# A change to a kernel

A Trainium2 kernel in Tile. Each change is traced through the code before it is run; then its result is given, and at the end why.

## The inputs

From the reference program:

~~~python
D_MODEL = 2048
BATCH = 1
SEQ = 512
DEPTH = 1
DEC_BATCH = 8
DEC_SEQ = 4
PAST_LEN = 512
PAGE_SIZE = 128
N_META = 16
D_ATTN = D_MODEL // 2
HEAD_DIM = 128
N_HEADS = D_ATTN // HEAD_DIM
D_CONV = D_MODEL // 2
CONV_WIDTH = 3
Q_BLOCK = 128
RMS_EPS = 1e-6
SB_BIAS_INIT = -7.0
SPLIT_SIZES = (D_ATTN, D_ATTN, D_ATTN, D_ATTN, D_CONV, D_CONV, D_CONV, D_CONV, D_MODEL, D_MODEL)
IN_COLS = sum(SPLIT_SIZES)
kernel_name = "stickbreak_shortconv_parallel_hybrid_step"
_drawn_inputs = setup_inputs
def setup_inputs(seed: int = 0) -> dict:
    key = jax.random.key(seed)
    ks = jax.random.split(key, 20)
    n_pages = PAST_LEN // PAGE_SIZE
    n_used = DEC_BATCH * n_pages
    n_pool = n_used + (n_used + 3) // 4
    perm = jax.random.permutation(ks[0], n_pool)
    page_table = perm[:n_used].reshape(DEC_BATCH, n_pages).astype(jnp.int32)
    nrm = lambda k, s, sc: jax.random.normal(k, s, jnp.float32) * sc
    return {
        "x_prompt": nrm(ks[1], (BATCH, SEQ, D_MODEL), 1.0),
        "x_sample": nrm(ks[2], (DEC_BATCH, DEC_SEQ, D_MODEL), 1.0),
        "cache_k": nrm(ks[3], (DEPTH, n_pool, PAGE_SIZE, N_HEADS, HEAD_DIM), 1.0),
        "cache_v": nrm(ks[4], (DEPTH, n_pool, PAGE_SIZE, N_HEADS, HEAD_DIM), 1.0),
        "state_conv": nrm(ks[5], (DEPTH, DEC_BATCH, CONV_WIDTH - 1, D_CONV), 1.0),
        "page_table": page_table,
        "meta_tokens": nrm(ks[6], (N_META, D_MODEL), 1.0),
        "g_pre": 1.0 + nrm(ks[7], (DEPTH, D_MODEL), 0.02),
        "w_in": nrm(ks[8], (DEPTH, D_MODEL, IN_COLS), D_MODEL ** -0.5),
        "b_sb": SB_BIAS_INIT + nrm(ks[16], (DEPTH, N_HEADS), 0.1),
        "b_gate": nrm(ks[9], (DEPTH, 2 * D_MODEL), 0.02),
        "w_conv": nrm(ks[10], (DEPTH, CONV_WIDTH, D_CONV), CONV_WIDTH ** -0.5),
        "b_conv": nrm(ks[11], (DEPTH, D_CONV), 0.02),
        "w_pa": nrm(ks[12], (DEPTH, D_ATTN, D_MODEL), D_ATTN ** -0.5),
        "w_pc": nrm(ks[13], (DEPTH, D_CONV, D_MODEL), D_CONV ** -0.5),
        "w_out": nrm(ks[14], (DEPTH, D_MODEL, D_MODEL), D_MODEL ** -0.5),
        "g_post": 1.0 + nrm(ks[15], (DEPTH, D_MODEL), 0.02),
    }
def setup_inputs(seed=0):
    import zlib
    import numpy as np
    out = dict(_drawn_inputs(seed))
    spreads = {}
    factors = {'b_sb': 8.0, 'b_gate': 8.0, 'b_conv': 3.676, 'g_post': 3.875}
    for name, (base, spread) in spreads.items():
        noise = np.random.default_rng([zlib.crc32(name.encode()), seed]).standard_normal(out[name].shape)
        drawn = base * np.exp(spread * noise) if base else spread * noise
        out[name] = __import__('jax').numpy.asarray(drawn.astype(out[name].dtype))
    for name, factor in factors.items():
        out[name] = (out[name] * factor).astype(out[name].dtype)
    return out
~~~

## The kernel

This version passes the check below.

~~~python
from contextlib import ExitStack
import concourse.bass as bass
import concourse.tile as tile
from concourse import mybir
from concourse.masks import make_identity
from concourse._compat import with_exitstack
F32 = mybir.dt.float32
F32R = mybir.dt.float32r
I32 = mybir.dt.int32
AF = mybir.ActivationFunctionType
ALU = mybir.AluOpType
PSUM = bass.MemoryType.PSUM
DRAM = bass.MemoryType.DRAM
P = 128
D = 2048
KD = D // P
NMETA = 16
SEQ = 512
TP = NMETA + SEQ
DB, DT = 8, 4
TS = DB * DT
T = TP + TS
MID = 288
ALL = ((0, MID), (MID, T))
QRY = ((NMETA, MID), (MID, T))
CNV = ((NMETA - 2, MID), (MID, T))
TQ = T - NMETA
PQ = SEQ
TT = 112
NT = T // TT
H = 8
DA = 1024
NPG = 4
NPOOL = 40
EPS = 1e-6
LNEXP = "natural_log_exp_and_others"
SCALE = P ** -0.5
GATE_Q, GATE_K, GATE_V, GATE_GA = 0, 1024, 2048, 3072
COL_CB, COL_CC, COL_CH, COL_GC, COL_MA, COL_MC = 4096, 5120, 6144, 7168, 8192, 10240
@with_exitstack
def hybrid_step_kernel(
    ctx: ExitStack,
    tc: tile.TileContext,
    x_prompt, x_sample, cache_k, cache_v, state_conv, page_table, meta_tokens,
    g_pre, w_in, b_sb, b_gate, w_conv, b_conv, w_pa, w_pc, w_out, g_post,
    y_prompt, y_sample, k_prompt, v_prompt, conv_prompt, k_sample, v_sample, conv_sample,
):
    nc = tc.nc
    pe, act, dve, pool = nc.tensor, nc.scalar, nc.vector, nc.gpsimd
    xp = x_prompt[0]
    xs = x_sample.rearrange("b t d -> (b t) d")
    yp = y_prompt[0]
    ys = y_sample.rearrange("b t d -> (b t) d")
    win = w_in[0]
    wout = w_out[0]
    kc = cache_k[0].rearrange("n s h d -> n s (h d)")
    vc = cache_v[0].rearrange("n s h d -> n s (h d)")
    const = ctx.enter_context(tc.tile_pool(name="const", bufs=1))
    dram = ctx.enter_context(tc.tile_pool(name="dram", bufs=1, space=DRAM))
    wraw = ctx.enter_context(tc.tile_pool(name="wraw", bufs=3))
    whl = ctx.enter_context(tc.tile_pool(name="whl", bufs=4))
    tok = ctx.enter_context(tc.tile_pool(name="tok", bufs=1))
    ps = ctx.enter_context(tc.tile_pool(name="ps", bufs=1, space=PSUM))
    def mm_ps():
        return ps.tile([P, 512], F32, tag="mm", name="mm", bufs=3)
    def z_ps():
        return ps.tile([P, 512], F32, tag="z", name="z", bufs=3)
    def o_ps():
        return ps.tile([P, 512], F32, tag="o", name="o", bufs=1)
    def t_ps():
        return ps.tile([P, 512], F32, tag="t", name="tp", bufs=1)
    ident = const.tile([P, P], F32, name="ident")
    make_identity(nc, ident)
    eps_c = const.tile([P, 1], F32, name="eps_c")
    dve.memset(eps_c, EPS)
    zero_c = const.tile([P, 1], F32, name="zero_c")
    dve.memset(zero_c, 0.0)
    one_c = const.tile([P, 1], F32, name="one_c")
    dve.memset(one_c, 1.0)
    neg_one = const.tile([P, P], F32R, name="neg_one")
    dve.memset(neg_one.bitcast(F32), -1.0)
    neg_u = const.tile([P, P], F32R, name="neg_u")
    h_hi = tok.tile([P, KD, T], F32R, tag="A", name="h_hi")
    h_lo = tok.tile([P, KD, T], F32R, tag="B", name="h_lo")
    def load_x(xt, i, eng):
        lo, hi = i * TT, (i + 1) * TT
        if i == 0:
            eng.dma_start(xt[0:NMETA, :], meta_tokens)
            eng.dma_start(xt[NMETA:TT, :], xp[0:TT - NMETA, :])
        elif hi <= TP:
            eng.dma_start(xt, xp[lo - NMETA:hi - NMETA, :])
        else:
            n = TP - lo
            eng.dma_start(xt[0:n, :], xp[lo - NMETA:SEQ, :])
            eng.dma_start(xt[n:TT, :], xs)
    def rstd_of(out, ss, tmp, n):
        v, r, t = tmp[:n, 0:1], tmp[:n, 1:2], tmp[:n, 2:3]
        dve.tensor_scalar(out=v, in0=ss, scalar1=1.0 / D, scalar2=EPS, op0=ALU.mult, op1=ALU.add)
        act.activation(r, v, AF.Ln)
        act.activation(r, r, AF.Exp, scale=-0.5)
        dve.tensor_mul(t, r, r)
        dve.tensor_mul(t, t, v)
        dve.tensor_scalar(out=t, in0=t, scalar1=-0.5, scalar2=1.5, op0=ALU.mult, op1=ALU.add)
        dve.tensor_mul(out, r, t)
    stx = ExitStack()
    sp = stx.enter_context(tc.tile_pool(name="start", bufs=2))
    g_bc = sp.tile([TT, D], F32, name="g_bc", bufs=1)
    tri = sp.tile([P, P], F32, name="tri", bufs=1)
    dve.memset(tri, -1.0)
    pool.affine_select(out=tri, in_=tri, pattern=[[-1, P]], compare_op=ALU.is_ge,
                       fill=0.0, base=0, channel_multiplier=1)
    dve.tensor_copy(neg_u, tri)
    act.preload_act_table_set(LNEXP)
    start_ps = [z_ps, z_ps, o_ps, t_ps]
    def norm_tile(i):
        xt = sp.tile([TT, D], F32, name="xt", bufs=3)
        load_x(xt, i, nc.sync)
        if i == 0:
            act.dma_start(g_bc, g_pre.broadcast_to([TT, D]))
        ss = sp.tile([TT, 1], F32, name="ss", bufs=2)
        sq = sp.tile([TT, D], F32, name="sq", bufs=1)
        act.activation(sq, xt, AF.Square, accum_out=ss)
        rs = sp.tile([TT, 1], F32, name="rs", bufs=2)
        tmp = sp.tile([TT, 4], F32, name="rtmp", bufs=2)
        rstd_of(rs, ss, tmp, TT)
        hn = sp.tile([TT, D], F32, name="hn", bufs=2)
        for c in range(2):
            cs = slice(c * 1024, (c + 1) * 1024)
            dve.scalar_tensor_tensor(out=hn[:, cs], in0=xt[:, cs], scalar=rs, in1=g_bc[:, cs],
                                     op0=ALU.mult, op1=ALU.mult)
        for kq in range(4):
            pt = start_ps[kq]()
            pv = pt[:, :4 * TT].rearrange("p (k t) -> p k t", t=TT)
            for k in range(4):
                pe.transpose(out=pv[:, k, :], in_=hn[:, (4 * kq + k) * P:(4 * kq + k + 1) * P],
                             identity=ident[:TT, :TT])
            dst = (slice(None), slice(4 * kq, 4 * kq + 4), slice(i * TT, (i + 1) * TT))
            act.copy(h_hi[dst], pv)
            dve.tensor_sub(h_lo[dst], pv, h_hi.bitcast(F32)[dst])
    def weights(srcs):
        units = []
        for s in srcs:
            raw = wraw.tile([P, 8, P], F32, tag="raw", name="raw")
            nc.sync.dma_start(raw, s.rearrange("(k p) c -> p k c", p=P))
            hi = whl.tile([P, 8, P], F32R, tag="hi", name="whi")
            lo = whl.tile([P, 8, P], F32R, tag="lo", name="wlo")
            act.copy(hi, raw)
            dve.tensor_sub(lo, raw, hi.bitcast(F32))
            units.append((hi, lo))
        return units
    def gemm_into(outs, units, rhs, ranges):
        nk = 8 * len(units)
        for o, (t0, t1) in zip(outs, ranges):
            for k in range(nk):
                hi, lo = units[k // 8]
                whi, wlo = hi[:, k % 8, :], lo[:, k % 8, :]
                rh, rl = rhs(k)
                for n, (w, r) in enumerate(((whi, rh), (whi, rl), (wlo, rh))):
                    pe.matmul(o, lhsT=w, rhs=r[:, t0:t1],
                              start=(k == 0 and n == 0), stop=(k == nk - 1 and n == 2))
    def gemm(units, rhs, ranges):
        outs = [mm_ps()[:, :t1 - t0] for t0, t1 in ranges]
        gemm_into(outs, units, rhs, ranges)
        return outs
    def win_srcs(c):
        return [win[0:1024, c:c + P], win[1024:2048, c:c + P]]
    def h_rhs(k):
        return h_hi[:, k, :], h_lo[:, k, :]
    def proj(c, ranges):
        return gemm(weights(win_srcs(c)), h_rhs, ranges)
    def parts(outs, ranges, base=0):
        return [(o, slice(t0 - base, t1 - base)) for o, (t0, t1) in zip(outs, ranges)]
    for i in range(3):
        norm_tile(i)
    ga_w = [weights(win_srcs(GATE_GA + h * P)) for h in range(2)]
    ga_o = [[], []]
    def ga_half(n):
        for h in range(2):
            o = mm_ps()[:, :QRY[n][1] - QRY[n][0]]
            gemm_into([o], ga_w[h], h_rhs, (QRY[n],))
            ga_o[h].append(o)
    ga_half(0)
    for i in range(3, NT):
        norm_tile(i)
    ga_half(1)
    stx.close()
    bsb = const.tile([P, H], F32, name="bsb")
    bg = const.tile([P, 32], F32, name="bg")
    wcv = const.tile([P, 4, 8], F32, name="wcv")
    stc = const.tile([P, 8, 16], F32, name="stc")
    pt_i = const.tile([1, DB * NPG], I32, name="pt_i")
    pool.dma_start(bsb, b_sb.broadcast_to([P, H]))
    pool.dma_start(pt_i, page_table.rearrange("b p -> (b p)").unsqueeze(0))
    with tc.tile_pool(name="tbl", bufs=1) as tp:
        bg_n = tp.tile([32, P], F32, name="bg_n")
        pool.dma_start(bg_n, b_gate.rearrange("o (j p) -> (o j) p", p=P))
        wc_n = tp.tile([32, P], F32, name="wc_n")
        pool.dma_start(wc_n[0:24, :], w_conv.rearrange("o i (j p) -> (o i j) p", p=P))
        pool.dma_start(wc_n[24:32, :], b_conv.rearrange("o (j p) -> (o j) p", p=P))
        st_n = tp.tile([16, DA], F32, name="st_n")
        pool.dma_start(st_n, state_conv.rearrange("o b r c -> (o b r) c"))
        pt = t_ps()
        pe.transpose(out=pt[:, 0:32], in_=bg_n, identity=ident[:32, :32])
        pe.transpose(out=pt[:, 32:64], in_=wc_n, identity=ident[:32, :32])
        for i in range(8):
            pe.transpose(out=pt[:, 64 + 16 * i:80 + 16 * i], in_=st_n[:, i * P:(i + 1) * P],
                         identity=ident[:16, :16])
        act.copy(bg, pt[:, 0:32])
        act.copy(wcv.rearrange("p a b -> p (a b)"), pt[:, 32:64])
        act.copy(stc.rearrange("p a b -> p (a b)"), pt[:, 64:192])
    a_scr = dram.tile([H, P, PQ], F32, name="a_scr")
    gate_scr = dram.tile([KD, P, 2, TQ], F32, name="gate_scr")
    q_scr = dram.tile([TS, DA], F32, name="q_scr")
    z_new = const.tile([TS, DB, H, DT], F32, name="z_new")
    sg_s = const.tile([P, H, TS], F32, name="sg_s")
    a_s = const.tile([P, H, TS], F32, name="a_s")
    v_new = const.tile([TS, H, P], F32, name="v_new")
    def softplus_parts(e, l, r, t, src, bias, neg_bias=None):
        act.activation(e, src, AF.Abs, bias=bias)
        act.activation(e, e, AF.Exp, scale=-1.0)
        act.activation(l, e, AF.Ln, bias=one_c[:e.shape[0]])
        act.activation(r, src, AF.Relu, bias=bias)
        dve.tensor_scalar(out=t, in0=e, scalar1=1.0, scalar2=-1.0, op0=ALU.add, op1=ALU.add)
        dve.tensor_sub(t, e, t)
        dve.tensor_add(r, r, l)
        dve.tensor_add(r, r, t)
    gctx = ExitStack()
    gp = gctx.enter_context(tc.tile_pool(name="gates", bufs=2))
    hctx = ExitStack()
    hp = hctx.enter_context(tc.tile_pool(name="heads", bufs=2))
    def split_evac(hi, lo, raw_hi, raw_lo, scale=None):
        if scale is None:
            act.copy(hi, raw_hi)
            dve.tensor_sub(lo, raw_lo, hi.bitcast(F32))
        else:
            act.activation(hi, raw_hi, AF.Copy, scale=scale)
            dve.scalar_tensor_tensor(out=lo, in0=raw_lo, scalar=scale, in1=hi.bitcast(F32),
                                     op0=ALU.mult, op1=ALU.subtract)
    def natural(raw, nat, nat_s):
        pt = t_ps()
        for st in range(4):
            pe.transpose(out=pt[:, st * P:(st + 1) * P], in_=raw[:, st * P:(st + 1) * P], identity=ident)
        act.copy(nat[:, 0:4, :].rearrange("p a b -> p (a b)"), pt)
        pt = t_ps()
        pe.transpose(out=pt[0:16, 0:P], in_=raw[:, 512:TP], identity=ident)
        pe.transpose(out=pt[0:TS, P:2 * P], in_=raw[:, TP:T], identity=ident)
        dve.tensor_copy(nat[0:16, 4, :], pt[0:16, 0:P])
        dve.tensor_copy(nat_s, pt[0:TS, P:2 * P])
    def head(h):
        o = proj(GATE_K + h * P, ALL)
        kr = hp.tile([P, T], F32, name="raw", bufs=1)
        khi = hp.tile([P, T], F32R, name="khi")
        klo = hp.tile([P, T], F32R, name="klo")
        for ob, s in parts(o, ALL):
            act.copy(kr[:, s], ob)
            split_evac(khi[:, s], klo[:, s], kr[:, s], kr[:, s])
        kn = hp.tile([P, 5, P], F32, name="nat", bufs=1)
        ks = hp.tile([TS, P], F32, name="ks", bufs=1)
        natural(kr, kn, ks)
        for dst, dst_s, nat, nat_s in ((k_prompt, k_sample, kn, ks),):
            pool.dma_start(dst[0, 0, 0:512, h, :].rearrange("(a p) d -> p a d", p=P), nat[:, 0:4, :])
            pool.dma_start(dst[0, 0, 512:TP, h, :], nat[0:16, 4, :])
            pool.dma_start(dst_s[0, :, :, h, :].rearrange("b t d -> (b t) d"), nat_s)
        o = proj(GATE_V + h * P, ALL)
        vr = hp.tile([P, T], F32, name="raw", bufs=1)
        for ob, s in parts(o, ALL):
            act.copy(vr[:, s], ob)
        vn = hp.tile([P, 5, P], F32, name="nat", bufs=1)
        natural(vr, vn, v_new[:, h, :])
        vhi = hp.tile([P, 5, P], F32R, name="vhi")
        vlo = hp.tile([P, 5, P], F32R, name="vlo")
        split_evac(vhi[:, 0:4, :], vlo[:, 0:4, :], vn[:, 0:4, :], vn[:, 0:4, :])
        split_evac(vhi[0:16, 4, :], vlo[0:16, 4, :], vn[0:16, 4, :], vn[0:16, 4, :])
        pool.dma_start(v_prompt[0, 0, 0:512, h, :].rearrange("(a p) d -> p a d", p=P), vn[:, 0:4, :])
        pool.dma_start(v_prompt[0, 0, 512:TP, h, :], vn[0:16, 4, :])
        pool.dma_start(v_sample[0, :, :, h, :].rearrange("b t d -> (b t) d"), v_new[:, h, :])
        o = proj(GATE_Q + h * P, QRY)
        qhi = hp.tile([P, T], F32R, name="qhi")
        qlo = hp.tile([P, T], F32R, name="qlo")
        for ob, s in parts(o, QRY):
            split_evac(qhi[:, s], qlo[:, s], ob, ob, SCALE)
        qs = hp.tile([P, TS], F32, name="qs", bufs=1)
        act.activation(qs, o[1][:, TP - MID:T - MID], AF.Copy, scale=SCALE)
        pt = t_ps()
        pe.transpose(out=pt[0:TS, 0:P], in_=qs, identity=ident)
        qn = hp.tile([TS, P], F32, name="qn", bufs=1)
        act.copy(qn, pt[0:TS, 0:P])
        pool.dma_start(q_scr[:, h * P:(h + 1) * P], qn)
        zt = z_ps()
        zz = zt[0:TS, 0:TS]
        for n, (l, r) in enumerate(((khi, qhi), (khi, qlo), (klo, qhi))):
            pe.matmul(zz, lhsT=l[:, TP:T], rhs=r[:, TP:T], start=(n == 0), stop=(n == 2))
        act.activation(z_new[:, :, h, :], zz.rearrange("p (b t) -> p b t", t=DT), AF.Identity,
                       bias=bsb[0:TS, h:h + 1])
        b = bsb[:, h:h + 1]
        ar = hp.tile([P, PQ], F32, name="ar", bufs=1)
        for t0, t1 in ((NMETA, 256), (256, TP)):
            N = t1 - t0
            ot = o_ps()[:, :N]
            dve.memset(ot, 0.0)
            sts = [st for st in range(5) if st * P < t1]
            S = hp.tile([P, 272], F32, name="S", bufs=2)
            dve.memset(S, 0.0)
            shi = slo = None
            for st in reversed(sts):
                s0 = st * P
                m = min(P, TP - s0)
                ts = max(t0, s0)
                n = t1 - ts
                diag = s0 + m > ts
                zz = z_ps()[:m, :n]
                for i, (l, r) in enumerate(((khi, qhi), (khi, qlo), (klo, qhi))):
                    pe.matmul(zz, lhsT=l[:, s0:s0 + m], rhs=r[:, ts:t1], start=(i == 0), stop=(i == 2))
                def tl(name, dt=F32, bufs=2):
                    bufs = 3 if name in ("e", "hi", "lo") else 2
                    return hp.tile([P, 272], dt, name=name, bufs=bufs)[:m, :n]
                e, l, r, t = tl("e"), tl("l"), tl("r"), tl("t")
                softplus_parts(e, l, r, t, zz, b[:m])
                if diag:
                    w = min(s0 + m - ts, n)
                    pool.affine_select(out=r[:, :w], in_=r[:, :w], pattern=[[1, w]], compare_op=ALU.is_gt,
                                       fill=0.0, base=ts - s0, channel_multiplier=-1)
                rhi, rlo = tl("hi", F32R), tl("lo", F32R)
                split_evac(rhi, rlo, r, r)
                last = shi is None
                pe.matmul(zz, lhsT=neg_u[:m, :m], rhs=rhi, start=False, stop=False, skip_group_check=True)
                pe.matmul(zz, lhsT=neg_u[:m, :m], rhs=rlo, start=False, stop=last, skip_group_check=True)
                if not last:
                    pe.matmul(zz, lhsT=neg_one[:, :m], rhs=shi[:, ts - t0:N], start=False, stop=False,
                              skip_group_check=True)
                    pe.matmul(zz, lhsT=neg_one[:, :m], rhs=slo[:, ts - t0:N], start=False, stop=True,
                              skip_group_check=True)
                A = tl("e")
                act.activation(A, zz, AF.Exp, bias=b[:m])
                if diag:
                    pool.affine_select(out=A[:, :w], in_=A[:, :w], pattern=[[1, w]], compare_op=ALU.is_gt,
                                       fill=0.0, base=ts - s0, channel_multiplier=-1)
                ahi, alo = tl("hi", F32R), tl("lo", F32R)
                split_evac(ahi, alo, A, A)
                oz = ot[:, ts - t0:N]
                for i, (l, r2) in enumerate(((vhi, ahi), (vhi, alo), (vlo, ahi))):
                    pe.matmul(oz, lhsT=l[:m, st, :], rhs=r2, start=False, stop=(st == 0 and i == 2),
                              skip_group_check=True)
                if st > 0:
                    dve.tensor_add(S[:m, ts - t0:N], S[:m, ts - t0:N], r)
                    shi = hp.tile([P, 272], F32R, name="shi", bufs=2)
                    slo = hp.tile([P, 272], F32R, name="slo", bufs=2)
                    split_evac(shi[:, :N], slo[:, :N], S[:, :N], S[:, :N])
            dve.tensor_mul(ar[:, t0 - NMETA:t1 - NMETA], ot, sga[:, h, t0 - NMETA:t1 - NMETA])
        pool.dma_start(a_scr[h], ar)
    sga = hp.tile([P, H, TQ], F32, name="sga", bufs=1)
    for h in range(H):
        o = ga_o[h] if h < 2 else proj(GATE_GA + h * P, QRY)
        for ob, s in parts(o, QRY, NMETA):
            act.activation(sga[:, h, s], ob, AF.Silu)
    dve.tensor_copy(sg_s, sga[:, :, PQ:TQ])
    tc.keep_in_program_order(act.preload_act_table_set(LNEXP))
    for h in range(H):
        head(h)
    hctx.close()
    dctx = ExitStack()
    dp = dctx.enter_context(tc.tile_pool(name="dec", bufs=2, side="right"))
    z_all = dp.tile([P, NPG, DB, H, DT], F32, name="z_all", bufs=1)
    A_all = dp.tile([P, NPG, DB, H, DT], F32, name="A_all", bufs=1)
    d1ctx = ExitStack()
    d1 = d1ctx.enter_context(tc.tile_pool(name="dec1", bufs=2, side="right"))
    page_reg = {}
    def page_tile(cache, b, pg):
        i = b * NPG + pg
        if i not in page_reg:
            page_reg[i] = pool.value_load(pt_i[0:1, i:i + 1], min_val=0, max_val=NPOOL - 1)
        val = page_reg[i]
        t = dp.tile([P, DA], F32, tag="page", name="page", bufs=6)
        pool.dma_start(t, cache[bass.ds(val, 1)].rearrange("o s c -> (o s) c"))
        return t
    def decode_steps():
        bias = dp.tile([P, DB, H, DT], F32, name="dbias", bufs=1)
        dve.tensor_copy(bias, bsb.unsqueeze(1).unsqueeze(3).broadcast_to([P, DB, H, DT]))
        for b in range(DB):
            qb = []
            for tp_ in range(2):
                qt = d1.tile([P, 2, DA], F32, name="qb", bufs=3)
                r0 = b * DT + 2 * tp_
                pool.dma_start(qt, q_scr[r0:r0 + 2, :].rearrange("t c -> (t c)").unsqueeze(0).broadcast_to([P, 2 * DA])
                               .rearrange("p (t c) -> p t c", t=2))
                qb.append(qt)
            for pg in range(NPG):
                kt = page_tile(kc, b, pg)
                for t in range(2):
                    pr = d1.tile([P, DA], F32, name="pr", bufs=2)
                    dve.tensor_mul(pr, kt, qb[0][:, t, :])
                    for h in range(H):
                        junk = d1.tile([P, P], F32, name="junk", bufs=2)
                        act.activation(junk, pr[:, h * P:(h + 1) * P], AF.Copy, accum_out=z_all[:, pg, b, h, t:t + 1])
                for t in range(2, DT):
                    for h in range(H):
                        prod = d1.tile([P, P], F32, name="prod", bufs=4)
                        dve.tensor_tensor_reduce(
                            out=prod, in0=kt[:, h * P:(h + 1) * P], in1=qb[t // 2][:, t % 2, h * P:(h + 1) * P],
                            scale=1.0, scalar=0.0, op0=ALU.mult, op1=ALU.add,
                            accum_out=z_all[:, pg, b, h, t:t + 1])
                yield
        d1ctx.close()
        d2 = dctx.enter_context(tc.tile_pool(name="dec2", bufs=2, side="right"))
        BHT = DB * H * DT
        def flat(x):
            return x.rearrange("p b h t -> p (b h t)")
        def tl(name, bufs=2):
            return d2.tile([P, BHT], F32, name=name, bufs=bufs)
        e, l, t = tl("de"), tl("dl"), tl("dt")
        S = tl("dS", 1)
        dve.memset(S, 0.0)
        zn = flat(z_new)
        rn = S[:TS]
        softplus_parts(e[:TS], l[:TS], rn, t[:TS], zn, zero_c[:TS])
        def mask_new(x):
            x3 = x.rearrange("p (b h t) -> p b h t", b=DB, h=H)
            for fn in (0, 1):
                if fn == 0:
                    pool.affine_select(out=x3, in_=x3, pattern=[[DT, DB], [0, H], [1, DT]], compare_op=ALU.is_gt,
                                       fill=0.0, base=0, channel_multiplier=-1)
                else:
                    pool.affine_select(out=x3, in_=x3, pattern=[[-DT, DB], [0, H], [0, DT]], compare_op=ALU.is_ge,
                                       fill=0.0, base=0, channel_multiplier=1)
        mask_new(rn)
        pn = z_ps()[:TS, :BHT]
        pe.matmul(pn, lhsT=neg_u.bitcast(F32)[:TS, :TS], rhs=rn, start=True, stop=True)
        arg = tl("darg")
        dve.tensor_add(arg[:TS], pn, zn)
        A_new = d2.tile([TS, BHT], F32, name="A_new", bufs=1)
        act.activation(A_new, arg[:TS], AF.Exp)
        mask_new(A_new)
        yield
        for pg in reversed(range(NPG)):
            zb = tl("dzb")
            dve.tensor_add(zb, flat(z_all[:, pg]), flat(bias))
            e, l, t, r = tl("de"), tl("dl"), tl("dt"), tl("dr")
            softplus_parts(e, l, r, t, zb, zero_c)
            pz = z_ps()[:, :BHT]
            pe.matmul(pz, lhsT=neg_u.bitcast(F32), rhs=r, start=True, stop=False)
            pe.matmul(pz, lhsT=neg_one.bitcast(F32), rhs=S, start=False, stop=True)
            arg = tl("darg")
            dve.tensor_add(arg, pz, zb)
            act.activation(flat(A_all[:, pg]), arg, AF.Exp)
            if pg > 0:
                dve.tensor_add(S, S, r)
            yield
        An = A_new.rearrange("p (b x) -> p b x", b=DB)
        vflat = v_new.rearrange("p h d -> p (h d)")
        for g in range(2):
            po = [z_ps(), z_ps()]
            for pg in range(NPG + 1):
                if pg < NPG:
                    vts = [page_tile(vc, 4 * g + j, pg) for j in range(4)]
                for hf in range(2):
                    for j in range(4):
                        bb = 4 * g + j
                        cs = slice(hf * 512, (hf + 1) * 512)
                        if pg < NPG:
                            lhs = A_all[:, pg, bb].rearrange("p h t -> p (h t)")
                            rhs = vts[j][:, cs]
                        else:
                            lhs, rhs = An[:, bb, :], vflat[:, cs]
                        pe.matmul(po[hf][32 * j:32 * (j + 1), :], lhsT=lhs, rhs=rhs, start=(pg == 0),
                                  stop=(pg == NPG), tile_position=(0, 32 * j), skip_group_check=True)
                yield
            ob = d2.tile([P, DA], F32, name="ob", bufs=1)
            for hf in range(2):
                act.copy(ob[:, hf * 512:(hf + 1) * 512], po[hf])
            for hf in range(2):
                pt = t_ps()
                for hh in range(4):
                    h = 4 * hf + hh
                    pe.transpose(out=pt[:, hh * P:(hh + 1) * P], in_=ob[:, h * P:(h + 1) * P], identity=ident)
                for hh in range(4):
                    h = 4 * hf + hh
                    src = pt[:, hh * P:(hh + 1) * P].rearrange("p (j h t) -> p j h t", h=H, t=DT)[:, :, h, :]
                    cs = slice(16 * g, 16 * (g + 1))
                    dve.tensor_mul(a_s[:, h, cs].rearrange("p (j t) -> p j t", t=DT), src,
                                   sg_s[:, h, cs].rearrange("p (j t) -> p j t", t=DT))
            yield
    dec = decode_steps()
    def dec_step(n=1):
        for _ in range(n):
            if next(dec, "end") == "end":
                return False
        return True
    for j in range(KD):
        gt = gp.tile([P, 2, TQ], F32, name="gt")
        for w, c in ((0, COL_MA), (1, COL_MC)):
            o = proj(c + j * P, QRY)
            for ob, s in parts(o, QRY, NMETA):
                act.activation(gt[:, w, s], ob, AF.Sigmoid, bias=bg[:, KD * w + j:KD * w + j + 1])
            dec_step()
        pool.dma_start(gate_scr[j], gt)
    gctx.close()
    UP, US = PQ + 2, DB * (DT + 2)
    C0 = NMETA - 2
    dec_step()
    cctx = ExitStack()
    cp = cctx.enter_context(tc.tile_pool(name="conv", bufs=2))
    c_raw = cp.tile([P, 8, TQ], F32, name="c_raw", bufs=1)
    a_hl = None
    actx = ExitStack()
    for i in range(8):
        o = proj(COL_CC + i * P, CNV)
        cc = cp.tile([P, T - C0], F32, name="cc", bufs=1)
        for ob, s in parts(o, CNV, C0):
            act.copy(cc[:, s], ob)
        dec_step(2)
        o = proj(COL_CH + i * P, CNV)
        u = cp.tile([P, UP + US], F32, name="u", bufs=2)
        up = u[:, 0:UP]
        us = u[:, UP:].rearrange("p (b t) -> p b t", t=DT + 2)
        act.copy(us[:, :, 0:2], stc[:, i, :].rearrange("p (b r) -> p b r", r=2))
        dve.tensor_mul(up[:, 0:MID - C0], o[0], cc[:, 0:MID - C0])
        dve.tensor_mul(up[:, MID - C0:UP], o[1][:, 0:TP - MID], cc[:, MID - C0:UP])
        dve.tensor_mul(us[:, :, 2:], o[1][:, TP - MID:T - MID].rearrange("p (b t) -> p b t", t=DT),
                       cc[:, UP:].rearrange("p (b t) -> p b t", t=DT))
        dec_step(2)
        y = cp.tile([P, TQ], F32, name="y", bufs=1)
        for yv, uv, sl in ((y[:, 0:PQ], up, lambda q: (slice(None), slice(q, q + PQ))),
                           (y[:, PQ:TQ].rearrange("p (b t) -> p b t", t=DT), us,
                            lambda q: (slice(None), slice(None), slice(q, q + DT)))):
            dve.tensor_scalar(out=yv, in0=uv[sl(0)], scalar1=wcv[:, 0, i:i + 1], scalar2=wcv[:, 3, i:i + 1],
                              op0=ALU.mult, op1=ALU.add)
            for q in (1, 2):
                dve.scalar_tensor_tensor(out=yv, in0=uv[sl(q)], scalar=wcv[:, q, i:i + 1], in1=yv,
                                         op0=ALU.mult, op1=ALU.add)
        o = proj(COL_GC + i * P, QRY)
        gc = cp.tile([P, TQ], F32, name="gc", bufs=1)
        for ob, s in parts(o, QRY, NMETA):
            act.activation(gc[:, s], ob, AF.Silu)
        dec_step(2)
        dve.tensor_mul(gc, gc, y)
        o = proj(COL_CB + i * P, QRY)
        for ob, s in parts(o, QRY, NMETA):
            dve.tensor_mul(c_raw[:, i, s], ob, gc[:, s])
        lt = cp.tile([P, 18], F32, name="lt", bufs=1)
        act.copy(lt[:, 0:2], up[:, PQ:PQ + 2])
        act.copy(lt[:, 2:18].rearrange("p (b r) -> p b r", r=2), us[:, :, DT:DT + 2])
        pt = t_ps()
        pe.transpose(out=pt[0:18, 0:P], in_=lt, identity=ident)
        ln = cp.tile([18, P], F32, name="ln", bufs=2)
        act.copy(ln, pt[0:18, 0:P])
        pool.dma_start(conv_prompt[0, 0, :, i * P:(i + 1) * P], ln[0:2, :])
        pool.dma_start(conv_sample.rearrange("o b r c -> (o b r) c")[:, i * P:(i + 1) * P], ln[2:18, :])
        more = dec_step(2)
        if not more and a_hl is None:
            dctx.close()
            ap_ = actx.enter_context(tc.tile_pool(name="a_hl", bufs=1, side="right"))
            a_hl = ap_.tile([P, KD, TQ], F32R, tag="a", name="a_hl")
        if a_hl is not None and i >= 4:
            for k in range(2 * (i - 4), 2 * (i - 4) + 2):
                ar = cp.tile([P, TQ], F32, name="arl", bufs=2)
                pool.dma_start(ar[:, 0:PQ], a_scr[k])
                dve.tensor_copy(ar[:, PQ:TQ], a_s[:, k, :])
                split_evac(a_hl[:, k, :], a_hl[:, 8 + k, :], ar, ar)
    c_hl = tok.tile([P, KD, TQ], F32R, tag="A", name="c_hl")
    for k in range(8):
        split_evac(c_hl[:, k, :], c_hl[:, 8 + k, :], c_raw[:, k, :], c_raw[:, k, :])
    cctx.close()
    m1 = tok.tile([P, KD, TQ], F32R, tag="B", name="m1")
    m2p = actx.enter_context(tc.tile_pool(name="m2", bufs=1, side="right"))
    m2 = m2p.tile([P, KD, TQ], F32R, tag="m2", name="m2")
    QH = ((0, MID - NMETA), (MID - NMETA, TQ))
    with tc.tile_pool(name="merge", bufs=2) as mp:
        for j in range(KD):
            cs = slice(j * P, (j + 1) * P)
            gt = mp.tile([P, 2, TQ], F32, name="gt", bufs=2)
            pool.dma_start(gt, gate_scr[j])
            oa = gemm(weights([w_pa[0][:, cs]]), lambda k: (a_hl[:, k, :], a_hl[:, 8 + k, :]), QH)
            for ob, s in parts(oa, QH):
                dve.tensor_mul(gt[:, 0, s], ob, gt[:, 0, s])
            oc = gemm(weights([w_pc[0][:, cs]]), lambda k: (c_hl[:, k, :], c_hl[:, 8 + k, :]), QH)
            mt = m1 if j < 8 else m2
            for ob, s in parts(oc, QH):
                dve.tensor_mul(gt[:, 1, s], ob, gt[:, 1, s])
                dve.tensor_add(gt[:, 0, s], gt[:, 0, s], gt[:, 1, s])
                split_evac(mt[:, j % 8, s], mt[:, 8 + j % 8, s], gt[:, 0, s], gt[:, 0, s])
    def m_rhs(k):
        mt = m1 if k < 8 else m2
        return mt[:, k % 8, :], mt[:, 8 + k % 8, :]
    RT = 96
    def region(pool_, tag, name):
        t = pool_.tile([P, KD, TQ], F32R, tag=tag, name=name).bitcast(F32).rearrange("p a b -> p (a b)")
        return t[:RT, 0:4 * D].rearrange("p (i d) -> p i d", i=4)
    regs = [region(tok, "A", "og_a"), region(ap_, "a", "og_b")]
    with tc.tile_pool(name="outp", bufs=2) as op:
        for hf, (q0, q1) in enumerate(QH):
            reg = regs[hf]
            tiles = [(q0, q0 + RT), (q0 + RT, q0 + 2 * RT), (q0 + 2 * RT, q1)]
            ssq = op.tile([RT, 3, KD], F32, name="ssq", bufs=2)
            for j in range(KD):
                cs = slice(j * P, (j + 1) * P)
                gpt = op.tile([RT, P], F32, name="gpt", bufs=2)
                pool.dma_start(gpt, g_post[:, cs].broadcast_to([RT, P]))
                o, = gemm(weights([wout[0:1024, cs], wout[1024:2048, cs]]), m_rhs, ((q0, q1),))
                orw = op.tile([P, q1 - q0], F32, name="orw", bufs=2)
                act.copy(orw, o)
                pt = z_ps()
                for i, (r0, r1) in enumerate(tiles):
                    n = r1 - r0
                    dst = pt[:n, i * P:(i + 1) * P]
                    pe.transpose(out=dst, in_=orw[:, r0 - q0:r1 - q0], identity=ident)
                    sq = op.tile([RT, P], F32, name="sq2", bufs=2)
                    act.activation(sq[:n], dst, AF.Square, accum_out=ssq[:n, i, j:j + 1])
                dve.tensor_mul(reg[:, 0:2, cs], pt[:RT, 0:2 * P].rearrange("p (i c) -> p i c", i=2),
                               gpt.unsqueeze(1).broadcast_to([RT, 2, P]))
                n = q1 - q0 - 2 * RT
                dve.tensor_mul(reg[:n, 2, cs], pt[:n, 2 * P:3 * P], gpt[:n])
            for i, (r0, r1) in enumerate(tiles):
                n = r1 - r0
                xt = regs[i][:n, 3, :] if i < 2 else op.tile([RT, D], F32, name="xr", bufs=1)[:n]
                np_ = min(r1, PQ) - r0
                pool.dma_start(xt[:np_], xp[r0:r0 + np_, :])
                if np_ < n:
                    pool.dma_start(xt[np_:], xs)
                ss = op.tile([RT, 1], F32, name="ss", bufs=3)[:n]
                dve.reduce_sum(ss, ssq[:n, i, :], axis=mybir.AxisListType.X)
                rs = op.tile([RT, 1], F32, name="rs", bufs=3)[:n]
                tmp = op.tile([RT, 4], F32, name="rtmp", bufs=3)
                rstd_of(rs, ss, tmp, n)
                for c in range(2):
                    cs = slice(c * 1024, (c + 1) * 1024)
                    dve.scalar_tensor_tensor(out=xt[:, cs], in0=reg[:n, i, cs], scalar=rs, in1=xt[:, cs],
                                             op0=ALU.mult, op1=ALU.add)
                    nc.sync.dma_start(yp[r0:r0 + np_, cs], xt[:np_, cs])
                    if np_ < n:
                        nc.sync.dma_start(ys[:, cs], xt[np_:, cs])
    actx.close()
_INS = ["x_prompt", "x_sample", "cache_k", "cache_v", "state_conv", "page_table", "meta_tokens",
        "g_pre", "w_in", "b_sb", "b_gate", "w_conv", "b_conv", "w_pa", "w_pc", "w_out", "g_post"]
_OUTS = [(1, SEQ, D), (DB, DT, D), (1, 1, TP, H, P), (1, 1, TP, H, P), (1, 1, 2, DA),
         (1, DB, DT, H, P), (1, DB, DT, H, P), (1, DB, 2, DA)]
def kernel(**inputs):
    import numpy as _np
    import concourse.bacc as _bacc
    from concourse.bass_utils import run_bass_kernel_spmd as _run
    nc = _bacc.Bacc("TRN2", target_bir_lowering=False, num_devices=1)
    arrays, args = {}, []
    for name in _INS:
        a = _np.ascontiguousarray(inputs[name])
        arrays[f"in_{name}"] = a
        args.append(nc.dram_tensor(f"in_{name}", a.shape, mybir.dt.from_np(a.dtype), kind="ExternalInput").ap())
    for i, shape in enumerate(_OUTS):
        args.append(nc.dram_tensor(f"out_{i}", shape, F32, kind="ExternalOutput").ap())
    with tile.TileContext(nc, schedule_with_timeline_sim=True) as tc:
        hybrid_step_kernel(tc, *args)
    r = _run(nc, [arrays], core_ids=[0])
    return tuple(r.results[0][f"out_{i}"] for i in range(len(_OUTS)))
~~~

## The check

Each version is built for the chip and then run in the instruction-level simulator with its race detector on. The run must end, and the outputs must be finite and agree with the reference within bounds. A version can fail by a data race, a semaphore race, a deadlock, NaN or inf, wrong values, a read of memory that it has not written, or a refusal by the build. The simulator fills memory that was never written with NaN and refuses most reads of bytes that still belong to an earlier tile. Tile gives a tile its slot at its first write; tiles of one tag take their slots in the order in which the code first writes them, while other ready work may be reordered; a deadlock over slots is found when the kernel is built.

## Change 1, to the kernel above

~~~diff
--- before.py
+++ after.py
@@ -208,6 +208,7 @@
         act.copy(bg, pt[:, 0:32])
         act.copy(wcv.rearrange("p a b -> p (a b)"), pt[:, 32:64])
         act.copy(stc.rearrange("p a b -> p (a b)"), pt[:, 64:192])
+    sg_scr = dram.tile([H, P, PQ], F32, name="sg_scr")
     a_scr = dram.tile([H, P, PQ], F32, name="a_scr")
     gate_scr = dram.tile([KD, P, 2, TQ], F32, name="gate_scr")
     q_scr = dram.tile([TS, DA], F32, name="q_scr")
@@ -246,6 +247,15 @@
         pe.transpose(out=pt[0:TS, P:2 * P], in_=raw[:, TP:T], identity=ident)
         dve.tensor_copy(nat[0:16, 4, :], pt[0:16, 0:P])
         dve.tensor_copy(nat_s, pt[0:TS, P:2 * P])
+    CH = ((NMETA, 256), (256, TP))
+    def blk(st, ch, c0):
+        ts = max(CH[ch][0], st * P)
+        return st, ch, c0, CH[ch][1] - ts, ts, min(P, TP - st * P)
+    BLK = {"B": [blk(1, 1, 0), blk(1, 0, 272), blk(4, 1, 400)],
+           "C": [blk(2, 1, 0), blk(3, 1, 272)],
+           "A": [blk(0, 1, 0), blk(0, 0, 272)]}
+    GW = {"A": 512, "B": 416, "C": 416}
+    GROUPS = ("B", "C", "A")
     def head(h):
         o = proj(GATE_K + h * P, ALL)
         kr = hp.tile([P, T], F32, name="raw", bufs=1)
@@ -293,67 +303,71 @@
         act.activation(z_new[:, :, h, :], zz.rearrange("p (b t) -> p b t", t=DT), AF.Identity,
                        bias=bsb[0:TS, h:h + 1])
         b = bsb[:, h:h + 1]
+        gt = {}
+        for g in GROUPS:
+            zt = z_ps()[:, :GW[g]]
+            for st, ch, c0, n, ts, m in BLK[g]:
+                s0 = st * P
+                if m < P:
+                    dve.memset(zt[:, c0:c0 + n], 0.0)
+                for i, (l, r) in enumerate(((khi, qhi), (khi, qlo), (klo, qhi))):
+                    pe.matmul(zt[:m, c0:c0 + n], lhsT=l[:, s0:s0 + m], rhs=r[:, ts:ts + n],
+                              start=(c0 == 0 and i == 0), stop=(i == 2), skip_group_check=True)
+            gt[g] = zt
+        def tl(name, g, dt=F32):
+            return hp.tile([P, 512], dt, name=name, bufs=3)[:, :GW[g]]
+        def mask(x, g):
+            for st, ch, c0, n, ts, m in BLK[g]:
+                w = min(st * P + m - ts, n)
+                if w > 0:
+                    pool.affine_select(out=x[:m, c0:c0 + w], in_=x[:m, c0:c0 + w], pattern=[[1, w]],
+                                       compare_op=ALU.is_gt, fill=0.0, base=ts - st * P, channel_multiplier=-1)
+        sp_ = {}
+        for g in GROUPS:
+            zt = gt[g]
+            e, l, r, t = tl("e", g), tl("l", g), tl("r", g), tl("lo", g)
+            softplus_parts(e, l, r, t, zt, b)
+            mask(r, g)
+            rhi, rlo = tl("hi", g, F32R), tl("lo", g, F32R)
+            split_evac(rhi, rlo, r, r)
+            for st, ch, c0, n, ts, m in BLK[g]:
+                sp_[st, ch] = (rhi[:m, c0:c0 + n], rlo[:m, c0:c0 + n], ts, n, m)
+        ot = o_ps()
+        dve.memset(ot, 0.0)
+        for g in GROUPS:
+            zt = gt[g]
+            for st, ch, c0, n, ts, m in BLK[g]:
+                ops = []
+                for (st2, ch2), (hi2, lo2, ts2, n2, m2_) in sp_.items():
+                    if ch2 == ch and st2 >= st:
+                        w = neg_u if st2 == st else neg_one
+                        for x in (hi2, lo2):
+                            ops.append((zt[:m, c0 + ts2 - ts:c0 + ts2 - ts + n2], w[:m2_, :m], x))
+                for i, (o, l, x) in enumerate(ops):
+                    pe.matmul(o, lhsT=l, rhs=x, start=False, stop=(i == len(ops) - 1), skip_group_check=True)
+        for g in GROUPS:
+            zt = gt[g]
+            A = tl("e", g)
+            act.activation(A, zt, AF.Exp, bias=b)
+            mask(A, g)
+            ahi, alo = tl("hi", g, F32R), tl("lo", g, F32R)
+            split_evac(ahi, alo, A, A)
+            for st, ch, c0, n, ts, m in BLK[g]:
+                for i, (l, x) in enumerate(((vhi, ahi), (vhi, alo), (vlo, ahi))):
+                    pe.matmul(ot[:, ts - NMETA:ts - NMETA + n], lhsT=l[:m, st, :], rhs=x[:m, c0:c0 + n],
+                              start=False, stop=(g == GROUPS[-1] and i == 2), skip_group_check=True)
         ar = hp.tile([P, PQ], F32, name="ar", bufs=1)
-        for t0, t1 in ((NMETA, 256), (256, TP)):
-            N = t1 - t0
-            ot = o_ps()[:, :N]
-            dve.memset(ot, 0.0)
-            sts = [st for st in range(5) if st * P < t1]
-            S = hp.tile([P, 272], F32, name="S", bufs=2)
-            dve.memset(S, 0.0)
-            shi = slo = None
-            for st in reversed(sts):
-                s0 = st * P
-                m = min(P, TP - s0)
-                ts = max(t0, s0)
-                n = t1 - ts
-                diag = s0 + m > ts
-                zz = z_ps()[:m, :n]
-                for i, (l, r) in enumerate(((khi, qhi), (khi, qlo), (klo, qhi))):
-                    pe.matmul(zz, lhsT=l[:, s0:s0 + m], rhs=r[:, ts:t1], start=(i == 0), stop=(i == 2))
-                def tl(name, dt=F32, bufs=2):
-                    bufs = 3 if name in ("e", "hi", "lo") else 2
-                    return hp.tile([P, 272], dt, name=name, bufs=bufs)[:m, :n]
-                e, l, r, t = tl("e"), tl("l"), tl("r"), tl("t")
-                softplus_parts(e, l, r, t, zz, b[:m])
-                if diag:
-                    w = min(s0 + m - ts, n)
-                    pool.affine_select(out=r[:, :w], in_=r[:, :w], pattern=[[1, w]], compare_op=ALU.is_gt,
-                                       fill=0.0, base=ts - s0, channel_multiplier=-1)
-                rhi, rlo = tl("hi", F32R), tl("lo", F32R)
-                split_evac(rhi, rlo, r, r)
-                last = shi is None
-                pe.matmul(zz, lhsT=neg_u[:m, :m], rhs=rhi, start=False, stop=False, skip_group_check=True)
-                pe.matmul(zz, lhsT=neg_u[:m, :m], rhs=rlo, start=False, stop=last, skip_group_check=True)
-                if not last:
-                    pe.matmul(zz, lhsT=neg_one[:, :m], rhs=shi[:, ts - t0:N], start=False, stop=False,
-                              skip_group_check=True)
-                    pe.matmul(zz, lhsT=neg_one[:, :m], rhs=slo[:, ts - t0:N], start=False, stop=True,
-                              skip_group_check=True)
-                A = tl("e")
-                act.activation(A, zz, AF.Exp, bias=b[:m])
-                if diag:
-                    pool.affine_select(out=A[:, :w], in_=A[:, :w], pattern=[[1, w]], compare_op=ALU.is_gt,
-                                       fill=0.0, base=ts - s0, channel_multiplier=-1)
-                ahi, alo = tl("hi", F32R), tl("lo", F32R)
-                split_evac(ahi, alo, A, A)
-                oz = ot[:, ts - t0:N]
-                for i, (l, r2) in enumerate(((vhi, ahi), (vhi, alo), (vlo, ahi))):
-                    pe.matmul(oz, lhsT=l[:m, st, :], rhs=r2, start=False, stop=(st == 0 and i == 2),
-                              skip_group_check=True)
-                if st > 0:
-                    dve.tensor_add(S[:m, ts - t0:N], S[:m, ts - t0:N], r)
-                    shi = hp.tile([P, 272], F32R, name="shi", bufs=2)
-                    slo = hp.tile([P, 272], F32R, name="slo", bufs=2)
-                    split_evac(shi[:, :N], slo[:, :N], S[:, :N], S[:, :N])
-            dve.tensor_mul(ar[:, t0 - NMETA:t1 - NMETA], ot, sga[:, h, t0 - NMETA:t1 - NMETA])
+        sg = hp.tile([P, TQ], F32, name="sg", bufs=2)
+        nc.sync.dma_start(sg[:, 0:PQ], sg_scr[h])
+        dve.tensor_mul(ar, ot, sg[:, 0:PQ])
         pool.dma_start(a_scr[h], ar)
-    sga = hp.tile([P, H, TQ], F32, name="sga", bufs=1)
     for h in range(H):
         o = ga_o[h] if h < 2 else proj(GATE_GA + h * P, QRY)
+        sg = hp.tile([P, TQ], F32, name="sg", bufs=2)
         for ob, s in parts(o, QRY, NMETA):
-            act.activation(sga[:, h, s], ob, AF.Silu)
-    dve.tensor_copy(sg_s, sga[:, :, PQ:TQ])
+            act.activation(sg[:, s], ob, AF.Silu)
+        dve.tensor_copy(sg_s[:, h, :], sg[:, PQ:TQ])
+        nc.sync.dma_start(sg_scr[h], sg[:, 0:PQ])
     tc.keep_in_program_order(act.preload_act_table_set(LNEXP))
     for h in range(H):
         head(h)
~~~

### Trace

1. The diff, hunk by hunk.
 - Hunk 1 adds the DRAM tile `sg_scr` [8,128,512].
 - Hunk 2 adds `CH`, `blk`, `BLK`, `GW` and `GROUPS`, plain Python tables of blocks.
 - Hunk 3 replaces the two-range loop of `head`. Three `z` banks now hold all score blocks. Tags `e`, `l`, `r`, `lo`, `hi` become [P,512] with bufs 3. Tags `t`, `S`, `shi`, `slo` go, and the output is one `o` bank 512 wide.
 - Hunk 3 also replaces `sga` by tag `sg` (bufs 2), a store to `sg_scr[h]`, and a per-head write of `sg_s`.

2. Block table, by hand as (st,ch): columns, first token, rows.
 - B: (1,1) 0..272, ts 256; (1,0) 272..400, ts 128, n 128; (4,1) 400..416, ts 512, n 16, m 16.
 - C: (2,1) 0..272, ts 256; (3,1) 272..416, ts 384, n 144.
 - A: (0,1) 0..272, ts 256; (0,0) 272..512, ts 16, n 240.
 
 The old loops visited st 0,1 for the first range and 0..4 for the second: seven blocks, the same seven. Widths 416, 416 and 512 match `GW`, and 512 fp32 is exactly one bank.

3. Does the single start damage a neighbour block? `start=(c0 == 0 and i == 0)` fires once per bank, on the first block, with m 128. The Trainium skill's PSUM page says this clears the bits of the whole bank on the quadrants written, here all four. The later products of block 1 add. Block 2 has clear bits, so its first product overwrites and the next two add. Correctness needs the starting matmul first. It is also the slot's first write, and the three matmul groups follow it on PE, where matmuls complete in program order. Their emitted order within a bank is the queue order that Tile keeps for two TensorE instructions.

4. Are all columns written before `softplus_parts(e, l, r, t, zt, b)` reads 128 rows? Block (4,1) writes 16 rows only. `dve.memset(zt[:, c0:c0 + n], 0.0)` covers columns 400..416 on all rows first. It does not alter bits, so the first matmul overwrites rows 0..15 and the bits become set for quadrant 0 on those columns. Nothing later writes rows 16 up. They hold 0, giving finite exp(b), with b near -56. Groups C and A have m 128 everywhere. DVE against PE on one bank is serialized, so neither NaN nor a collision arises.

5. The chain, by hand.
 - Block (4,1): only st2=4, `neg_u[:16,:16]`, target 400..416.
 - Block (1,1): (1,1) at 0..272 with `neg_u`; (4,1) at 256..272 with `neg_one[:16,:128]`; (2,1) at 0..272; (3,1) at 128..272.
 - Block (1,0): itself alone.
 - Block (0,0): (1,0) lands at 272+112=384 up to 512; itself 272..512.
 - Block (0,1): four later blocks plus itself, all inside 0..272.
 
 The old `S` held the sum of later r before the split; now the split parts are summed in PSUM. Same quantity, with comparable rounding. K and M agree: lhsT is [m2,m] and rhs is [m2,n2].

6. Masks. The old `diag` is s0+m>ts. New w: (1,1) 0, (1,0) 128, (4,1) 16, (2,1) 128, (3,1) 128, (0,1) negative, (0,0) 112. The w>0 cases are the old diagonal ones, with the same base ts-s0. `r` and `A` are SBUF, so GpSimd may touch them.

7. Does the `lo` tag deadlock? First writes go tB, rloB, tC, rloC, tA, rloA over 3 slots, while rloB, rloC and rloA all live until the chain, which follows every softplus.
 - tB, rloB and tC fill the slots.
 - rloC takes tB's slot, free after `dve.tensor_add(r, r, t)`.
 - tA takes tC's slot; rloA takes tA's slot, as t is dead by then.
 
 A strict rotation would give tA the slot of rloB, whose last reader needs rloA, a cycle. Tile allocates from a pool of free slots, so the release of tC serves. At most three are live at any time: {rloB, rloC, tA}, then {rloB, rloC, rloA}.

8. The `hi` tag: three rhi fill it, and ahi of B follows the chain, which needs no ahi. `alo` is alike. `e`: each e dies after softplus and A comes later. `l` and `r` do not outlive their group's split.

9. The `z` tag, bufs 3: the small `zz` for `z_new` takes one slot, freed by its Identity activation; B and C take two and A takes the freed one. The next head's `zz` waits for B's Exp, which depends only on chain matmuls of its own head. No cycle there.

10. Output. `ot` is zeroed over 512 columns, and all matmuls have start False. Set bits add onto 0; clear bits overwrite once, then add. Targets ts-16: A covers 240..512 and 0..240, B 240..512, 112..240 and 496..512, C 240..512 and 368..512, all within 512. Each matmul has M 128, so no quadrant is partly covered. `x[:m]` with `l[:m, st, :]` leaves out the filler rows of block (4,1); vhi rows 0..15 of slot 4 are written.

11. `sg`. Silu writes 544 columns in two pieces, and `sg_s[:, h, :]` takes 32. The store sends 512 to `sg_scr[h]`. In `head`, the load fills 0:512 and only those are read. The DMA page of the Trainium skill says one queue does not order a dependent DMA, so the completion wait is needed. `sg_scr` is a Tile DRAM tile with recorded accesses, which supplies it. `tensor_mul(ar, ot, sg)` has one PSUM input. The four `ga_o` tiles on three `mm` slots still drain: Silu of head 0 needs a free `sg` and no fourth `mm` slot.

12. Space in the heads pool per partition. Removed: `sga` 17408, `S` 2176, `shi`/`slo` 4352, and old e/hi/lo/l/r/t 16320, together 40256. Added: 15 × 2048 = 30720 plus `sg` 4352, together 35072. It shrinks. PSUM stays 3+3+1+1 = 8 banks.

13. Weighing. No certain fault emerged. The riskiest new access is the first write of group A's `t` in tag `lo` while two rlo tiles are held; it is closed by the last read of C's `t`, `dve.tensor_add(r, r, t)`, which frees a slot. Next is the shared-bank start, closed by `start=(c0 == 0 and i == 0)` on the first block issued. The forecast is a pass, with the residual risk on slot handling.

Verdict before the run: it passes the check (chance of passing: 84 in 100).

### Result

The version passed the check.

## Why change 1 passed

A near version was refused by the build:

~~~text
ValueError: Not enough space for pool "heads" with 82.3125 kb per partition, max_allocated=0 in MemoryType.SB. There was 75.84375 kb per partition left
  Pool allocated at kernel.py:230
  line 659, in kernel: hybrid_step_kernel(tc, *args)
~~~

From that version to this one:

~~~diff
--- before.py
+++ after.py
@@ -209,4 +209,5 @@
         act.copy(wcv.rearrange("p a b -> p (a b)"), pt[:, 32:64])
         act.copy(stc.rearrange("p a b -> p (a b)"), pt[:, 64:192])
+    sg_scr = dram.tile([H, P, PQ], F32, name="sg_scr")
     a_scr = dram.tile([H, P, PQ], F32, name="a_scr")
     gate_scr = dram.tile([KD, P, 2, TQ], F32, name="gate_scr")
@@ -312,5 +313,5 @@
                 for i, (l, r) in enumerate(((khi, qhi), (khi, qlo), (klo, qhi))):
                     pe.matmul(zt[:m, c0:c0 + n], lhsT=l[:, s0:s0 + m], rhs=r[:, ts:ts + n],
-                              start=(i == 0), stop=(i == 2))
+                              start=(c0 == 0 and i == 0), stop=(i == 2), skip_group_check=True)
             gt[g] = zt
         def tl(name, g, dt=F32):
@@ -357,12 +358,15 @@
                               start=False, stop=(g == GROUPS[-1] and i == 2), skip_group_check=True)
         ar = hp.tile([P, PQ], F32, name="ar", bufs=1)
-        dve.tensor_mul(ar, ot, sga[:, h, 0:PQ])
+        sg = hp.tile([P, TQ], F32, name="sg", bufs=2)
+        nc.sync.dma_start(sg[:, 0:PQ], sg_scr[h])
+        dve.tensor_mul(ar, ot, sg[:, 0:PQ])
         pool.dma_start(a_scr[h], ar)
-    sga = hp.tile([P, H, TQ], F32, name="sga", bufs=1)
     for h in range(H):
         o = ga_o[h] if h < 2 else proj(GATE_GA + h * P, QRY)
+        sg = hp.tile([P, TQ], F32, name="sg", bufs=2)
         for ob, s in parts(o, QRY, NMETA):
-            act.activation(sga[:, h, s], ob, AF.Silu)
-    dve.tensor_copy(sg_s, sga[:, :, PQ:TQ])
+            act.activation(sg[:, s], ob, AF.Silu)
+        dve.tensor_copy(sg_s[:, h, :], sg[:, PQ:TQ])
+        nc.sync.dma_start(sg_scr[h], sg[:, 0:PQ])
     tc.keep_in_program_order(act.preload_act_table_set(LNEXP))
     for h in range(H):
~~~

Two places could most easily have broken: SBUF space and the shared `z` banks. The near version kept `sga = hp.tile([P, H, TQ], F32, name="sga", bufs=1)`, 17408 bytes per partition, beside fifteen 2048-byte tiles. With the pool's other 36160 bytes that makes 84288, exactly the message's 82.3125 kb against 75.84375 left, 6.46875 too many. Here `sg = hp.tile([P, TQ], F32, name="sg", bufs=2)` costs 4352 bytes, so the pool needs 71232 bytes, 69.5625 kb, and fits. The gates wait in `sg_scr` and `nc.sync.dma_start(sg[:, 0:PQ], sg_scr[h])` brings them back. Tile's recorded dependency orders that load after the store.

The space rule comes from the message. The bank rule comes from the Trainium skill's PSUM page: a start clears the bits of the whole bank on the quadrants written. The near version's `start=(i == 0)` would clear an earlier block's bits, so the first chain matmul onto that block would overwrite its scores. The build stopped first, so that is not run. Here `start=(c0 == 0 and i == 0)` clears once per bank, before every neighbour, and the later blocks' first products overwrite.

The unwritten rows of block (4,1) are covered by `dve.memset(zt[:, c0:c0 + n], 0.0)`, and `x[:m]` keeps them out of the output matmul.

The trace in hindsight. The forecast was right. Steps 3 and 12 decided it: the single start per bank, and a pool that shrinks from 40256 to 35072 bytes in the tiles that changed. Both sums recount, and the near message confirms the pool arithmetic to the byte. Step 12 formed no pool total; comparison with the fitting version sufficed. Step 11's ordering rests on Tile tracking DRAM tiles, and step 7's on slots being taken from whichever are free; the pass settles both for this build and simulator. Step 13 ranked the `lo` slots as the riskiest access. The near diff leaves those lines alone, so its message says nothing about them; the real margins lay in space and the start flag. The pass does not settle behaviour on a chip.

To carry over. When score blocks that later matmuls still add onto are batched into wider tiles that share PSUM banks, add up the pool in bytes with every tile that stays resident, and allow at most one start per bank and quadrant, on the first matmul issued there.
